# Sample-retention slots spread from four to eight, group-norm phase and its DMA triggers moved four slots later, and finer waits at the start of the branch projection

A Trainium2 kernel in raw Bass, reviewed for correctness before it was run.

## The reference

~~~python
import math
import jax, jax.numpy as jnp
from jax import lax
import numpy as np
D_MODEL = 2048
BATCH = 1
SEQ = 512
DEPTH = 1
DEC_BATCH = 8
DEC_SEQ = 8
PAST_LEN = 2048
PAGE_SIZE = 128
HEAD_DIM_A = 64
N_HEADS_A = D_MODEL // 128
N_KV_A = N_HEADS_A // 4
GROUP_A = N_HEADS_A // N_KV_A
WINDOW = 128
ATTN_BLOCK = 128
N_HEADS_R = 8
DK_R = D_MODEL // (4 * N_HEADS_R)
DV_R = 2 * DK_R
RET_CHUNK = 128
PEER_HEADS = 8
N_KEYS = 128
N_EXPERTS = N_KEYS * N_KEYS
PEER_TOPK = 16
D_KEY = 256
D_KEY_HALF = D_KEY // 2
PEER_BLOCK = 128
PLE_DIM = 256
ROPE_THETA = 10000.0
EPS = 1e-6
NEG_INF = -1e30
IN_SIZES = (N_HEADS_A * HEAD_DIM_A, N_KV_A * HEAD_DIM_A, N_KV_A * HEAD_DIM_A,
            N_HEADS_R * DK_R, N_HEADS_R * DK_R, N_HEADS_R * DV_R, N_HEADS_R * DV_R,
            D_MODEL, D_MODEL)
IN_COLS = sum(IN_SIZES)
kernel_name = "hybrid_swa_retention_peer_step"
def _rms_norm(x, g):
    xf = x.astype(jnp.float32)
    y = xf * lax.rsqrt(jnp.mean(xf * xf, axis=-1, keepdims=True) + EPS)
    return (y * g.astype(jnp.float32)).astype(x.dtype)
def _rope(x, pos):
    d = x.shape[-1]
    inv = ROPE_THETA ** (-jnp.arange(0, d, 2, dtype=jnp.float32) / d)
    ang = pos.astype(jnp.float32)[:, None] * inv[None, :]
    cos = jnp.cos(ang)[:, None, :]
    sin = jnp.sin(ang)[:, None, :]
    xf = x.astype(jnp.float32)
    x1, x2 = xf[..., : d // 2], xf[..., d // 2:]
    return jnp.concatenate([x1 * cos - x2 * sin, x2 * cos + x1 * sin], axis=-1).astype(x.dtype)
def _sink_window_attention(q, k, v, q_pos, k_pos, sinks):
    s = jnp.einsum('bnqkgd,bnskd->bnkgqs', q, k).astype(jnp.float32) * (q.shape[-1] ** -0.5)
    diff = q_pos[:, :, None] - k_pos[:, None, :]
    ok = (diff >= 0) & (diff <= WINDOW) & (k_pos[:, None, :] >= 0)
    s = jnp.where(ok[None, :, None, None], s, NEG_INF)
    sink = sinks.astype(jnp.float32)[None, None, :, :, None, None]
    m = jnp.maximum(s.max(axis=-1, keepdims=True), sink)
    e = jnp.exp(s - m)
    p = e / (e.sum(axis=-1, keepdims=True) + jnp.exp(sink - m))
    return jnp.einsum('bnkgqs,bnskd->bnqkgd', p.astype(v.dtype), v)
def _retention(q, k, v, s0):
    Bn, T, H, _ = q.shape
    dv = v.shape[-1]
    C = math.gcd(T, RET_CHUNK)
    NC = T // C
    log_g = jnp.log1p(-jnp.exp2(-5.0 - jnp.arange(H, dtype=jnp.float32)))
    i = jnp.arange(C, dtype=jnp.float32)
    diff = i[:, None] - i[None, :]
    intra = jnp.where(diff[None] >= 0, jnp.exp(jnp.maximum(diff, 0.0)[None] * log_g[:, None, None]), 0.0)
    cross = jnp.exp((i + 1.0)[:, None] * log_g[None, :])
    kdec = jnp.exp((C - 1.0 - i)[:, None] * log_g[None, :])
    cdec = jnp.exp(C * log_g)
    def to_chunks(a):
        return a.astype(jnp.float32).reshape(Bn, NC, C, H, a.shape[-1]).transpose(1, 0, 2, 3, 4)
    def step(s, qkv):
        qc, kc, vc = qkv
        att = jnp.einsum('bihd,bjhd->bhij', qc, kc) * intra[None]
        o = (jnp.einsum('bhij,bjhv->bihv', att, vc)
             + jnp.einsum('bihd,bhdv->bihv', qc, s) * cross[None, :, :, None])
        s = s * cdec[None, :, None, None] + jnp.einsum('bjhd,bjhv->bhdv', kc * kdec[None, :, :, None], vc)
        return s, o
    s_fin, o = lax.scan(step, s0.astype(jnp.float32), (to_chunks(q), to_chunks(k), to_chunks(v)))
    o = o.transpose(1, 0, 2, 3, 4).reshape(Bn, T, H, dv)
    return o, s_fin.astype(s0.dtype)
def _peer(h, w_query, sub_keys, u_tab, v_tab):
    T = h.shape[0]
    qry = (h @ w_query).reshape(T, PEER_HEADS, 2, D_KEY_HALF)
    sc = jnp.einsum('thpc,pnc->thpn', qry, sub_keys).astype(jnp.float32)
    top_s, top_i = lax.top_k(sc, PEER_TOPK)
    comb = (top_s[:, :, 0, :, None] + top_s[:, :, 1, None, :]).reshape(T, PEER_HEADS, PEER_TOPK * PEER_TOPK)
    cidx = (top_i[:, :, 0, :, None] * N_KEYS + top_i[:, :, 1, None, :]).reshape(T, PEER_HEADS, PEER_TOPK * PEER_TOPK)
    best_s, best_j = lax.top_k(comb, PEER_TOPK)
    eidx = jnp.take_along_axis(cidx, best_j, axis=-1)
    gate = jax.nn.softmax(best_s, axis=-1)
    nblk = -(-T // PEER_BLOCK)
    pad = nblk * PEER_BLOCK - T
    hp = jnp.pad(h, ((0, pad), (0, 0))).reshape(nblk, PEER_BLOCK, D_MODEL)
    ip = jnp.pad(eidx, ((0, pad), (0, 0), (0, 0))).reshape(nblk, PEER_BLOCK, PEER_HEADS, PEER_TOPK)
    gp = jnp.pad(gate, ((0, pad), (0, 0), (0, 0))).reshape(nblk, PEER_BLOCK, PEER_HEADS, PEER_TOPK)
    def blk(args):
        hb, ib, gb = args
        u = u_tab[ib]
        a = jnp.einsum('bd,bhkd->bhk', hb, u).astype(jnp.float32)
        a = jax.nn.gelu(a, approximate=False) * gb
        return jnp.einsum('bhk,bhkd->bd', a.astype(v_tab.dtype), v_tab[ib])
    out = lax.map(blk, (hp, ip, gp)).reshape(nblk * PEER_BLOCK, D_MODEL)[:T]
    return out.astype(h.dtype)
def _layer(x, pe, pos0, k_buf, v_buf, s0, ln1, w_in, sinks, ln_ret, w_br_a, w_br_r, w_o,
           ln2, w_query, sub_keys, peer_u, peer_v, ln_ple, w_ple_gate, w_ple_proj):
    Bn, T, _ = x.shape
    pos = pos0 + jnp.arange(T, dtype=jnp.int32)
    h = _rms_norm(x, ln1)
    offs = [sum(IN_SIZES[:j]) for j in range(1, len(IN_SIZES))]
    q_a, k_a, v_a, q_r, k_r, v_r, g_r, gate_a, gate_r = jnp.split(h @ w_in, offs, axis=-1)
    q_a = _rope(q_a.reshape(Bn, T, N_HEADS_A, HEAD_DIM_A), pos).reshape(Bn, T, N_KV_A, GROUP_A, HEAD_DIM_A)
    k_a = _rope(k_a.reshape(Bn, T, N_KV_A, HEAD_DIM_A), pos)
    v_a = v_a.reshape(Bn, T, N_KV_A, HEAD_DIM_A)
    if k_buf is None:
        NB = T // ATTN_BLOCK
        qb = q_a.reshape(Bn, NB, ATTN_BLOCK, N_KV_A, GROUP_A, HEAD_DIM_A)
        kb = k_a.reshape(Bn, NB, ATTN_BLOCK, N_KV_A, HEAD_DIM_A)
        vb = v_a.reshape(Bn, NB, ATTN_BLOCK, N_KV_A, HEAD_DIM_A)
        k_ctx = jnp.concatenate([jnp.concatenate([jnp.zeros_like(kb[:, :1]), kb[:, :-1]], axis=1), kb], axis=2)
        v_ctx = jnp.concatenate([jnp.concatenate([jnp.zeros_like(vb[:, :1]), vb[:, :-1]], axis=1), vb], axis=2)
        q_pos = pos.reshape(NB, ATTN_BLOCK)
        k_pos = q_pos[:, :1] - ATTN_BLOCK + jnp.arange(2 * ATTN_BLOCK, dtype=jnp.int32)[None, :]
        new_k, new_v = k_a[:, -WINDOW:], v_a[:, -WINDOW:]
    else:
        k_all = jnp.concatenate([k_buf.astype(k_a.dtype), k_a], axis=1)
        v_all = jnp.concatenate([v_buf.astype(v_a.dtype), v_a], axis=1)
        qb, k_ctx, v_ctx = q_a[:, None], k_all[:, None], v_all[:, None]
        q_pos = pos[None, :]
        k_pos = (pos0 - WINDOW + jnp.arange(WINDOW + T, dtype=jnp.int32))[None, :]
        new_k, new_v = k_all[:, -WINDOW:], v_all[:, -WINDOW:]
    o_a = _sink_window_attention(qb, k_ctx, v_ctx, q_pos, k_pos, sinks.reshape(N_KV_A, GROUP_A))
    br_a = o_a.reshape(Bn, T, N_HEADS_A * HEAD_DIM_A) @ w_br_a
    q_r = _rope(q_r.reshape(Bn, T, N_HEADS_R, DK_R), pos)
    k_r = _rope(k_r.reshape(Bn, T, N_HEADS_R, DK_R), pos) * (DK_R ** -0.5)
    v_r = v_r.reshape(Bn, T, N_HEADS_R, DV_R)
    o_r, s_new = _retention(q_r, k_r, v_r, s0)
    mu = o_r.mean(axis=-1, keepdims=True)
    var = jnp.mean((o_r - mu) ** 2, axis=-1, keepdims=True)
    o_r = (o_r - mu) * lax.rsqrt(var + EPS) * ln_ret.astype(jnp.float32).reshape(N_HEADS_R, DV_R)
    o_r = o_r.reshape(Bn, T, N_HEADS_R * DV_R).astype(x.dtype) * jax.nn.silu(g_r)
    br_r = o_r @ w_br_r
    x = x + (jax.nn.sigmoid(gate_a) * br_a + jax.nn.sigmoid(gate_r) * br_r) @ w_o
    h2 = _rms_norm(x, ln2)
    x = x + _peer(h2.reshape(Bn * T, D_MODEL), w_query, sub_keys, peer_u, peer_v).reshape(Bn, T, D_MODEL)
    x = x + jax.nn.sigmoid(_rms_norm(x, ln_ple) @ w_ple_gate) * (pe @ w_ple_proj)
    return x, new_k, new_v, s_new
def setup_inputs(seed: int = 0) -> dict:
    key = jax.random.key(seed)
    ks = jax.random.split(key, 24)
    f = jnp.float32
    nrm = lambda k, shape, s=1.0: jax.random.normal(k, shape, f) * s
    gain = lambda k, shape: 1.0 + 0.02 * jax.random.normal(k, shape, f)
    return {
        "x_prompt": nrm(ks[0], (BATCH, SEQ, D_MODEL)),
        "x_sample": nrm(ks[1], (DEC_BATCH, DEC_SEQ, D_MODEL)),
        "cache_k_win": nrm(ks[2], (DEPTH, DEC_BATCH, WINDOW, N_KV_A, HEAD_DIM_A)),
        "cache_v_win": nrm(ks[3], (DEPTH, DEC_BATCH, WINDOW, N_KV_A, HEAD_DIM_A)),
        "state_ret": nrm(ks[4], (DEPTH, DEC_BATCH, N_HEADS_R, DK_R, DV_R)),
        "p_prompt": nrm(ks[5], (DEPTH, BATCH, SEQ, PLE_DIM)),
        "p_sample": nrm(ks[6], (DEPTH, DEC_BATCH, DEC_SEQ, PLE_DIM)),
        "ln1": gain(ks[7], (DEPTH, D_MODEL)),
        "w_in": nrm(ks[8], (DEPTH, D_MODEL, IN_COLS), D_MODEL ** -0.5),
        "attn_sinks": nrm(ks[9], (DEPTH, N_HEADS_A), 0.5),
        "ln_ret": gain(ks[10], (DEPTH, N_HEADS_R * DV_R)),
        "w_branch_attn": nrm(ks[11], (DEPTH, N_HEADS_A * HEAD_DIM_A, D_MODEL), (N_HEADS_A * HEAD_DIM_A) ** -0.5),
        "w_branch_ret": nrm(ks[12], (DEPTH, N_HEADS_R * DV_R, D_MODEL), (N_HEADS_R * DV_R) ** -0.5),
        "w_out": nrm(ks[13], (DEPTH, D_MODEL, D_MODEL), D_MODEL ** -0.5),
        "ln2": gain(ks[14], (DEPTH, D_MODEL)),
        "w_peer_query": nrm(ks[15], (DEPTH, D_MODEL, PEER_HEADS * D_KEY), D_MODEL ** -0.5),
        "peer_sub_keys": nrm(ks[16], (DEPTH, 2, N_KEYS, D_KEY_HALF), D_KEY_HALF ** -0.5),
        "peer_u": nrm(ks[17], (DEPTH, N_EXPERTS, D_MODEL), D_MODEL ** -0.5),
        "peer_v": nrm(ks[18], (DEPTH, N_EXPERTS, D_MODEL), PEER_HEADS ** -0.5),
        "ln_ple": gain(ks[19], (DEPTH, D_MODEL)),
        "w_ple_gate": nrm(ks[20], (DEPTH, D_MODEL, D_MODEL), D_MODEL ** -0.5),
        "w_ple_proj": nrm(ks[21], (DEPTH, PLE_DIM, D_MODEL), PLE_DIM ** -0.5),
        "ln_final": gain(ks[22], (D_MODEL,)),
    }
def reference(x_prompt, x_sample, cache_k_win, cache_v_win, state_ret, p_prompt, p_sample,
              ln1, w_in, attn_sinks, ln_ret, w_branch_attn, w_branch_ret, w_out, ln2,
              w_peer_query, peer_sub_keys, peer_u, peer_v, ln_ple, w_ple_gate, w_ple_proj, ln_final):
    xp, xs = x_prompt, x_sample
    kp_l, vp_l, sp_l, ks_l, vs_l, ss_l = [], [], [], [], [], []
    for i in range(DEPTH):
        lw = (ln1[i], w_in[i], attn_sinks[i], ln_ret[i], w_branch_attn[i], w_branch_ret[i], w_out[i],
              ln2[i], w_peer_query[i], peer_sub_keys[i], peer_u[i], peer_v[i],
              ln_ple[i], w_ple_gate[i], w_ple_proj[i])
        s0 = jnp.zeros((xp.shape[0], N_HEADS_R, DK_R, DV_R), xp.dtype)
        xp, kp, vp, sp = _layer(xp, p_prompt[i], 0, None, None, s0, *lw)
        xs, kn, vn, sn = _layer(xs, p_sample[i], PAST_LEN, cache_k_win[i], cache_v_win[i], state_ret[i], *lw)
        kp_l.append(kp); vp_l.append(vp); sp_l.append(sp)
        ks_l.append(kn); vs_l.append(vn); ss_l.append(sn)
    y_prompt = _rms_norm(xp, ln_final)
    y_sample = _rms_norm(xs, ln_final)
    return (y_prompt, y_sample, jnp.stack(kp_l), jnp.stack(vp_l), jnp.stack(sp_l),
            jnp.stack(ks_l), jnp.stack(vs_l), jnp.stack(ss_l))
_drawn_inputs = setup_inputs
def setup_inputs(seed=0):
    import zlib
    import numpy as np
    out = dict(_drawn_inputs(seed))
    spreads = {}
    factors = {'attn_sinks': 31.979, 'ln_ret': 11.412, 'ln_ple': 200.0, 'ln_final': 22.543, 'ln2': 9.599}
    for name, (base, spread) in spreads.items():
        noise = np.random.default_rng([zlib.crc32(name.encode()), seed]).standard_normal(out[name].shape)
        drawn = base * np.exp(spread * noise) if base else spread * noise
        out[name] = __import__('jax').numpy.asarray(drawn.astype(out[name].dtype))
    for name, factor in factors.items():
        out[name] = (out[name] * factor).astype(out[name].dtype)
    return out
~~~

## The kernel before

This version passed the check below.

Parts that the change does not touch are left out, as marked.

~~~python
from contextlib import ExitStack, contextmanager
import numpy as np
import concourse.bass as bass
from concourse import mybir
F32 = mybir.dt.float32
F32R = mybir.dt.float32r
U32 = mybir.dt.uint32
ALU = mybir.AluOpType
ACT = mybir.ActivationFunctionType
AX = mybir.AxisListType
P = 128
D = 2048
KD = D // P
NP_TOK, NB_S, NS_S = 512, 8, 8
T = NP_TOK + NB_S * NS_S
TH = T // 2
TT = 5
ROWS = [P] * 4 + [T - 4 * P]
HA, KVA, DA = 16, 4, 64
HR, DKR, DVR = 8, 64, 128
PH, NK, TOPK = 8, 128, 16
PAST = 2048
EPS = 1e-6
QA, KA, VA, QR, KR, VR = 0, 8, 10, 12, 16, 20
N_FEAT = 28
ROPE = [*range(QA, KA + 2), *range(QR, KR + 4)]
VALUES = [VA, VA + 1, *range(VR, VR + 8)]
N_KEEP = 18
GR, GA, GB = 0, 8, 24
N_SPILL = 40
B_IN = 0
B_BR = B_IN + (N_FEAT + N_SPILL) * 2
B_O = B_BR + KD * 2
B_Q = B_O + KD * 2
B_U = B_Q + KD * 2
NCHUNK = NK
GRP = 4
NG = NCHUNK // GRP
GT = 32
NGT = T // GT
NPRE = NG
PRE = NPRE * GRP
TX = 32
TG = P + TX
GR_X = 5
NK_G = GR_X * TX
TD = T - TG
ND = TD // GT
UA = 24
UG = 4 * ND
B_PG = B_U + 2 * NCHUNK
N_BLOCKS = B_PG + 36
W_V = B_U + 2 * NCHUNK
NV = 8 * NG
SKIP = NV
A_IN, A_BR = 0, N_FEAT
A_O = A_BR + 2 * KD
A_Q = A_O + KD
A_PG = A_Q + KD
R_IN, R_U = 0, N_SPILL
R_PG = R_U + NCHUNK
SCALE = DA ** -0.5
N_H0 = 4
N_HF = 6
N_SLOT = 2 * N_SPILL
S_RET, S_SMP, S_MEAN, S_ROOT, S_PAIR = 42, 58, 62, 71, 72
def kept(f):
    return f if f < VA else KA + 2 + 2 * (f % 4) + (f >= KR)
def item(s, first, n):
    return s - first if 0 <= s - first < n else None
class Chain:
    def __init__(self, eng, sem):
        self.eng, self.sem, self.n, self.loops = eng, sem, 0, []
    def did(self, ins):
        ins.then_inc(self.sem, 1)
        self.n += 1
    def wait(self, back=0):
        v = self.n - back
        for reg, per in self.loops:
            v = reg * per + v
        self.eng.wait_ge(self.sem, v)
    @contextmanager
    def loop(self, count, per):
        with self.eng.Fori(0, count) as i:
            start = self.n
            self.loops.append((i, per))
# ... lines 87 to 97 left out
def build(nc, d, o):
    ctx = ExitStack()
    with ctx:
        base = (nc.sbuf_base + 63) // 64 * 64
        limit = base + nc.sbuf_bytes_remaining - 64
        def at(name, shape, dt, offset):
            size = 4
            for s in shape[1:]:
                size *= s
            assert offset % 4 == 0 and base + offset + size <= limit, (name, offset, size, limit - base)
            return nc.alloc_sbuf_tensor_at(name, shape, dt, offset=base + offset)
        def run(start, *items):
# ... lines 110 to 117 left out
        TB = T * 4
# ... lines 119 to 202 left out
        v_rows = nc.dram_tensor("v_rows", (NK * NK, D), F32, kind="Internal").ap()
# ... lines 204 to 214 left out
        PS = ctx.enter_context(nc.psum_tensor("PS", [P, 8, 512], F32))
        def ring_a(t):
            return PS[:, 2 * (t % 2):2 * (t % 2) + 2, 0:TH]
        def ring_f(t):
            return PS[:, 2 * t:2 * t + 2, 0:TH] if t < 4 else ring_a(t)
        def ring_b(t):
            return PS[:, 4 + 2 * (t % 2):6 + 2 * (t % 2), 0:TH]
        names = """raw0 raw1 hi lo used free_a free_b vt const ones x0 x1 x2 x3 x4 x5 x6 x7 x_again s0 s0_out gn0 gn1 gab0 gab1 gin0 gin1
# ... lines 223 to 225 left out
            rt_mm rt_at rt_qx rt_o rt_of rt_sf ro_c st_mm st_at st_kb st_o st_of st_s st_sf
            gn_h gn_mu gn_dd gn_q gn_v gn_vv gn_rt gn_rs gn_b gn_s gn_x gn_hi gn_done gsig
            tabf tabr tabn smalls ck0 ck1 cv0 cv1
            oah oab m_done sc_mm sc_f ft_x ft_e ft_g tr_g trf_g oh g_mm g_ev gat ahi a_rdy pas asp0 asp1 gl0 gl1
            v_raw0 v_raw1 v_raw2 v_raw3 v_hi v_lo v_used v_free relaid index el0 el1 row0 row1 row2 row3 row4
            a_sel axpy gx_t gx sqd ssq summed sgm xl yd""".split()
        S = {n: ctx.enter_context(nc.semaphore("s_" + n)) for n in names}
        s_raw = [S["raw0"], S["raw1"]]
# ... lines 234 to 236 left out
        def _(sp):
# ... lines 238 to 271 left out
            def values(g, loops=(), more=True):
                bl = [(r, 8 * n) for r, n in loops]
                for j in range(8):
                    if more and j == 0:
                        sp.wait_ge(S["gat"], at_step(GRP * (g + 1), [(r, GRP * n) for r, n in loops]))
                        gated_inputs(g + 2, g % 2, loops)
# ... lines 278 to 302 left out
        def _(pool):
# ... lines 304 to 340 left out
            def states(t):
                pool.dma_start(s0[t][:], d["state"][:, t]).then_inc(S["s0"], 16)
            def new_state(t):
                pool.wait_ge(S["st_sf"], 2 * t + 2)
                pool.dma_start(o["s_smp"][:, t], s0[t][:]).then_inc(S["s0_out"], 16)
            def gates(p):
                for h in (2 * p, 2 * p + 1):
                    pool.dma_start(gn_g[p % 2][:, h % 2], d["spill"][GR + h]).then_inc(S[f"gn{p % 2}"], 16)
            def oa_low(h):
                pool.wait_ge(S["oah"], h + 1)
                nc.gpsimd.tensor_tensor(oa_lo[:, h], o_a[:, h], oa_hi[:, h].bitcast(F32), ALU.subtract
                                        ).then_inc(S["oab"], 1)
            for t in range(N_SPILL):
# ... lines 354 to 360 left out
                    if b < 4:
                        keys(b + 4)
                    cached(b + 2)
                    if b < 4:
                        keys(b + 5)
                    cached(b + 3)
                if t == 19:
                    pool.wait_ge(S["bs_mm"], NB_S)
                    pool.wait_ge(S["kv_out"], 32)
                    states(0)
                    pool.dma_start(intra_s[:], d["intra_s"]).then_inc(S["tabn"], 16)
                    pool.wait_ge(S["bs_t"], NB_S)
                    states(1)
                    pool.wait_ge(S["bs_o"], NB_S)
                    states(2)
                    pool.wait_ge(S["bs_m"], NB_S)
                    states(3)
                if t == 28:
                    pool.wait_ge(S["rt_sf"], 16)
                    pool.dma_start(o["s_pr"], s_prompt[:]).then_inc(S["sp_out"], 16)
                    new_state(0)
                    new_state(1)
                if t == 29:
                    new_state(2)
                    new_state(3)
                if t == 31:
                    pool.wait_ge(S["s0_out"], 64)
                    for u in range(2):
                        pool.wait_ge(S[f"spill{u}"], 16 * 4)
                    gates(0)
                    gates(1)
                if 31 <= t < 35:
                    oa_low(2 * (t - 31))
                    oa_low(2 * (t - 31) + 1)
                if t in (35, 36):
                    pool.wait_ge(S["gn_x"], 2 * (t - 34))
                    gates(t - 33)
            for u in range(2):
                pool.wait_ge(S[f"spill{u}"], 16 * (N_SPILL // 2))
            pool.wait_ge(S["gn_rs"], 1)
            pool.wait_ge(S["gn_b"], HR)
            for u in range(2):
                for r in range(2):
                    pool.dma_start(g_ab[:, u, r], d["spill"][u + (GA if r == 0 else GB)]).then_inc(S[f"gab{u}"], 16)
            with pool.Fori(1, KD // 2) as i:
                for u in range(2):
                    pool.wait_ge(S["m_done"], i * 2 + (u - 1))
                    for r in range(2):
                        pool.dma_start(g_ab[:, u, r], d["spill"][i * 2 + (u + (GA if r == 0 else GB))]
                                       ).then_inc(S[f"gab{u}"], 16)
            pool.wait_ge(s_used, B_O)
            pool.dma_start(x[:], d["xT"]).then_inc(S["x_again"], 16)
            def split(b, loops=()):
                pool.wait_ge(s_hi, at_step(b + 1, loops))
                nc.gpsimd.tensor_tensor(wlo[:, b % 2], raw[:, b % 2], whi[:, b % 2].bitcast(F32), ALU.subtract
                                        ).then_inc(s_lo, 1)
            def put(t, loops=(), per=1, more=True):
# ... lines 418 to 482 left out
        def _(act):
# ... lines 484 to 587 left out
            def retained(n):
                c, t = n // 4, n % 4
                act.wait_ge(S["rt_o"], n + 1)
                nc.scalar.activation(o_r[:, 2 * t:2 * t + 2, c * P:(c + 1) * P], PS[:, 2:4, 0:P],
                                     ACT.Copy).then_inc(S["ro_c"], 1)
            def retained_s(t):
                act.wait_ge(S["st_o"], t + 1)
                nc.scalar.activation(o_r[:, 2 * t:2 * t + 2, NP_TOK:T], PS[:, 2, 0:P].rearrange(
# ... lines 596 to 608 left out
            def or_high(h):
                act.wait_ge(S["gn_x"], h + 1)
                nc.scalar.activation(or_hi[:, h], o_r[:, h], ACT.Copy).then_inc(S["gn_hi"], 1)
            for s in range(N_SLOT):
# ... lines 613 to 616 left out
                elif s < 32 + NB_S:
                    exps_s(s - 32)
                h = item(s, S_MEAN, HR)
                if h is not None:
                    squared(h)
                    oa_high(h)
                if s == S_ROOT:
                    act.wait_ge(S["gn_vv"], 1)
                    nc.scalar.activation(gn_root[0:HR], gn_var[0:HR], ACT.Sqrt).then_inc(S["gn_rt"], 1)
                    swish(0)
                if s and s % 2 == 0:
                    spilled(s // 2 - 1)
                if s >= 16:
                    relay(s // 2 - 8, 2 + s % 2)
                if s == 0:
                    values_turned(len(VALUES) - 1)
                elif s < 33:
                    copy_pt(s - 1)
                elif s < 33 + NB_S:
                    copy_pts(s - 33)
                n = item(s, S_RET, 16)
                if n is not None:
                    retained(n)
                t = item(s, S_SMP, 4)
                if t is not None:
                    retained_s(t)
                p = item(s, S_PAIR, HR // 2)
                if p is not None:
                    for h in (2 * p, 2 * p + 1):
                        or_high(h)
                    if p < HR // 2 - 1:
                        swish(p + 1)
            split(B_BR + 1)
            spilled(N_SPILL - 1)
            def weights(b0, n, loops=()):
                with act.Fori(0, n) as j:
                    split(b0, [*loops, (j, 2)])
                    split(b0 + 1, [*loops, (j, 2)])
            with act.Fori(0, KD // 2) as j:
                for u in range(2):
                    act.wait_ge(S[f"gab{u}"], j * 32 + 32)
                    nc.scalar.activation(g_ab[:, u], g_ab[:, u], ACT.Sigmoid).then_inc(S["gsig"], 1)
                    split(B_BR + 2 * u + 2, [(j, 4)])
                    relay(j * 2 + u, 4)
                    split(B_BR + 2 * u + 3, [(j, 4)])
            for j in range(KD):
# ... lines 663 to 761 left out
            def values(g, loops=(), more=True):
                for j in range(8):
                    if more or j < 5:
                        value_high(8 * g + j + 3, loops)
                    if more and j in (0, 2, 4, 5):
                        high(GRP * (g + 1) + (j + 1) // 2, loops, g > 0 and j == 0)
            values(0)
            with act.Fori(0, (NG - 2) // 2) as i:
# ... lines 770 to 799 left out
            def squared_and_weighed(t):
                act.wait_ge(S["pas"], t + 1)
                square(3, t)
                act.wait_ge(S["sqd"], 3 * KD + t + 1)
                nc.scalar.activation(x[:, t], x[:, t], ACT.Copy, scale=lns[:, 3, t:t + 1]).then_inc(S["xl"], 1)
            for t in range(KD):
                if 0 < t < KD - 1:
# ... lines 807 to 817 left out
        def _(dve):
# ... lines 819 to 828 left out
            def inverse_root(rstd=rstd, rms_m=rms_m, b=None):
                ch.did(v.reciprocal(rstd[:], rstd[:]))
                if b is not None:
                    split(b)
                ch.wait()
# ... lines 834 to 1017 left out
            def state(n):
# ... lines 1019 to 1021 left out
                else:
# ... lines 1023 to 1025 left out
                    dve.wait_ge(S["ro_c"], n + 1)
                    dst = o_r[:, 2 * t:2 * t + 2, c * P:(c + 1) * P]
                    v.tensor_tensor(dst, dst, PS[:, 2:4, P:2 * P], ALU.add).then_inc(S["rt_of"], 1)
            def retained_s(t):
                if t < 2:
                    dve.wait_ge(S["rt_o"], 16)
                else:
                    dve.wait_ge(S["st_o"], t - 1)
                v.tensor_tensor(qx[:, t % 2, 0:64], feat[:, kept(QR + t), NP_TOK:T], cross[:, t, P:P + 64], ALU.mult
                                ).then_inc(S["rt_qx"], 1)
                dve.wait_ge(S["st_mm"], t + 1)
                v.tensor_tensor(att[0:64, t % 2, :, 0:64], PS[0:64, 0:2, 0:64], intra_s[0:64, 2 * t:2 * t + 2],
                                ALU.mult).then_inc(S["st_at"], 1)
                if t:
                    dve.wait_ge(S["st_s"], 2 * t)
                for u in range(2):
                    h = 2 * t + u
                    v.tensor_tensor(kb[0:64, u], k_tok[0:64, 4, h].unsqueeze(1).broadcast_to([64, NB_S, DKR]),
                                    mkd[0:64, h].unsqueeze(2).broadcast_to([64, NB_S, DKR]), ALU.mult
                                    ).then_inc(S["st_kb"], 1)
            def state_s(t):
                dve.wait_ge(S["ro_c"], 16 + t + 1)
                dst = o_r[:, 2 * t:2 * t + 2, NP_TOK:T]
                v.tensor_tensor(dst, dst, PS[:, 2:4, P:P + 64], ALU.add).then_inc(S["st_of"], 1)
                for q in range(2):
                    dve.wait_ge(S["st_s"], 2 * t + q + 1)
                    st = s0[t][:, 4 * q:4 * q + 4]
                    v.scalar_tensor_tensor(st, st, cdec[:, 1, t:t + 1],
                                           PS[:, q, :].rearrange("p (b v) -> p b v", b=4),
                                           ALU.mult, ALU.add).then_inc(S["st_sf"], 1)
            def heads():
                dve.wait_ge(S["sp_out"], 16)
                dve.wait_ge(S["st_o"], 4)
                for h in range(HR):
                    v.tensor_scalar(head_h[:, h], iota[:, 0:HR], float(h), None, ALU.is_equal).then_inc(S["gn_h"], 1)
                v.tensor_copy(pick_h[:], ident[0:HR, 0:HR].unsqueeze(2).broadcast_to([HR, HR, P])
                              ).then_inc(S["gn_h"], 1)
            def centred(h):
                dve.wait_ge(S["gn_mu"], h + 1)
                v.scalar_tensor_tensor(halves(o_r[:, h]), PS[:, 0:2, 0:TH], -1.0 / DVR, halves(o_r[:, h]),
                                       ALU.mult, ALU.add).then_inc(S["gn_dd"], 1)
            def roots():
                dve.wait_ge(S["gn_v"], HR)
                dve.wait_ge(S["s0_out"], 64)
                v.tensor_scalar(halves(gn_var[0:HR]), PS[0:HR, 2:4, 0:TH], 1.0 / DVR, EPS, ALU.mult, ALU.add
# ... lines 1071 to 1080 left out
            def scaled(p):
# ... lines 1082 to 1088 left out
                for h in pair:
                    ch.wait(back=1 - h % 2)
                    v.tensor_tensor(o_r[:, h], o_r[:, h], gn_g[p % 2][:, h % 2], ALU.mult).then_inc(S["gn_x"], 1)
                for h in pair:
                    dve.wait_ge(S["gn_hi"], h + 1)
                    v.tensor_tensor(or_lo[:, h], o_r[:, h], or_hi[:, h].bitcast(F32), ALU.subtract
                                    ).then_inc(S["gn_done"], 1)
            dve.wait_ge(S["rope"], len(ROPE))
            for p in range(2):
                ch.did(v.tensor_copy(qs[:, :, p].rearrange("p b (g s) -> p g b s", g=4),
                                     feat[:, QA + 4 * p:QA + 4 * p + 4, NP_TOK:T].rearrange(
                                         "p g (b s) -> p g b s", b=NB_S)))
            dve.wait_ge(S["as_e"], 2)
            for s in range(N_SLOT):
                if s < 32:
                    a_mask(s)
                elif s < 32 + NB_S:
                    if s == 32:
                        dve.wait_ge(S["smalls"], 48)
                    b_mask(s - 32)
                n = item(s, S_RET, 16)
                if n is not None:
                    if n == 0:
                        dve.wait_ge(S["tabn"], 48)
                    retained(n)
                t = item(s, S_SMP, 4)
                if t is not None:
                    retained_s(t)
                h = item(s, S_MEAN, HR)
                if h is not None:
                    if h == 0:
                        heads()
                    centred(h)
                if s == S_ROOT:
                    roots()
                if s:
                    split(2 * N_FEAT + s + 1)
                if s < 32:
                    a_prob(s)
                elif s < 32 + NB_S:
                    b_prob(s - 32)
                if 2 <= s < 34:
                    a_out(s - 2)
                elif 34 <= s < 34 + NB_S:
                    b_out(s - 34)
                if n is not None:
                    state(n)
                if t is not None:
                    state_s(t)
                p = item(s, S_PAIR, HR // 2)
                if p is not None:
                    scaled(p)
            split(B_BR + 1)
            with ch.loop(KD // 2, 4) as i:
                for u in range(2):
                    dve.wait_ge(S["gsig"], i * 2 + (u + 1))
                    for r in range(2):
                        b = B_BR + 2 * u + r
                        split(b + 2, [(i, 4)])
                        v.tensor_tensor(halves(br_t[:, r]), ring_a(r), halves(g_ab[:, u, r]), ALU.mult
                                        ).then_inc(s_free_a, 1)
                    dve.wait_ge(s_free_a, i * 4 + (A_BR + 2 * u + 2))
                    ch.did(v.tensor_tensor(br_t[:, 2], br_t[:, 0], br_t[:, 1], ALU.add))
                    ch.wait()
                    hi_lo(br_t[:, 2], h_hi[:, i * 2 + u], h_lo[:, i * 2 + u]).then_inc(S["m_done"], 1)
                    dve.wait_ge(S["m_done"], i * 2 + (u + 1))
            dve.wait_ge(S["x_again"], 16)
            def add_output(j):
                dve.wait_ge(s_used, B_O + 2 * j + 2)
                xt = halves(x[:, j])
                v.tensor_tensor(xt, xt, ring_a(j), ALU.add).then_inc(s_free_a, 1)
            for j in range(KD - 1):
                split(B_O + 2 * j + 2)
# ... lines 1162 to 1180 left out
            def query(t, loops=()):
# ... lines 1182 to 1187 left out
                dve.wait_ge(s_used, at_step(B_Q + 2 * t + 2, bl))
                v.tensor_tensor(halves(qf[:, t % 2]), ring_a(t), halves(rstd[:]), ALU.mult).then_inc(s_free_a, 1)
            def settled():
                ch.wait()
# ... lines 1192 to 1319 left out
            def gate_out(b, n, loops=()):
                u = b % 2
                if n == 0 and b >= 2:
                    dve.wait_ge(S[f"gput{u}"], at_step(16 * (b // 2), [(r, 16) for r in loops]))
                both = PS[:, 2 * (n % 2):2 * (n % 2) + 2].rearrange("p b (q r i) -> p (b q) i r", q=2, r=2)
# ... lines 1325 to 1399 left out
            def values(g, loops=(), more=True):
                bl = [(r, 8 * n) for r, n in loops]
                fl = [(r, KD * n) for r, n in loops]
                steps = [(g, i) for i in range(GR_X if not more else GR_X - 1)]
                if g:
                    steps = [(g - 1, GR_X - 1), *steps]
                turns = (0, 0, 1, 2, 3, 4) if not more else (4, 5, 6, 7) if g == 0 else (1, 2, 3, 6, 7)
                if g:
                    dve.wait_ge(S["v_free"], at_step(KD * g, fl))
                if g:
                    picked(g, loops)
                for j in range(8):
# ... lines 1412 to 1415 left out
                    if more or j < 5:
                        value_low(8 * g + j + 3, loops)
                    if more and j in (1, 3, 5, 6):
                        low(GRP * (g + 1) + j // 2, loops)
                    if more and j in (0, 2, 4, 5):
                        product(GRP * (g + 1) + (j + 1) // 2, loops)
                    if g == 0 and j == 3:
                        picked(g, loops)
                    for turn, (round, i) in zip(turns, steps):
                        if turn == j:
                            axpy(round, i, loops)
                    if not more and j >= 5:
                        if j == 5:
                            for q in range(2):
# ... lines 1430 to 1450 left out
            def projected(n):
# ... lines 1452 to 1454 left out
                else:
                    dve.wait_ge(s_used, B_PG + q + 1)
                v.tensor_copy(halves(proj[:, n]), ring_a(n)).then_inc(s_free_a, 1)
            def low_part(k):
                dve.wait_ge(S["hhi"], 4 * KD + k + 1)
# ... lines 1460 to 1475 left out
            for n in range(KD):
                projected(n)
                if n >= 3 and n % 2 == 1:
                    low_part((n - 3) // 2)
                if n in (5, 9, 13):
# ... lines 1481 to 1487 left out
            def ple(t, loops=(), more=True):
                bl, tl = [(r, 4) for r in loops], [(r, 2) for r in loops]
                more = more and (t > 0 or loops)
                if more:
                    split(B_PG + 6 + 2 * t, bl)
# ... lines 1493 to 1507 left out
            for k in range(KD):
                dve.wait_ge(S["xl"], k + 1)
                v.tensor_tensor(x[:, k], x[:, k], rstd2[:], ALU.mult).then_inc(S["yd"], 1)
        @block.tensor
        def _(pe):
            mm = nc.tensor.matmul
            def tile(dst, w, slot_k, xh, xl, ks, first, last, at=0):
                slot, m, kt = slot_k
                wh = whi[:, slot].rearrange("p (m k) c -> p m k c", k=kt)
                wl = wlo[:, slot].rearrange("p (m k) c -> p m k c", k=kt)
                for n, k in enumerate(ks):
                    for r, (w, xx) in enumerate(((wh, xh), (wh, xl), (wl, xh))):
                        for a in range(2):
                            ins = mm(dst[:, a], w[:, m, at + n], xx[:, k, a * TH:(a + 1) * TH],
                                     start=first and n == 0 and r == 0,
                                     stop=last and n == len(ks) - 1 and r == 2)
                return ins
            def full_tile(dst, b, xh, xl, loops=(), h0=None):
                for s in range(2):
                    pe.wait_ge(s_lo, at_step(b + s + 1, loops))
                    if h0 is not None:
                        for k in range(8):
                            pe.wait_ge(S["h_done"], h0 + 8 * s + k + 1)
                            ins = tile(dst, None, ((b + s) % 2, 0, 8), xh, xl, [8 * s + k], s + k == 0,
                                       s * k == 7, at=k)
                        ins.then_inc(s_used, 1)
                        continue
                    tile(dst, None, ((b + s) % 2, 0, 8), xh, xl, range(8 * s, 8 * s + 8), s == 0, s == 1
                         ).then_inc(s_used, 1)
            def counted_tile(dst, b):
# ... lines 1538 to 1582 left out
            for t in range(N_H0 + 1, N_FEAT):
                pe.wait_ge(s_free_a, t - 1)
                pe.wait_ge(s_lo, 2 * t + 1)
                if t == N_H0 + 1:
                    for k in range(8):
                        pe.wait_ge(S["h_done"], KD + k + 1)
                        ins = tile(ring_a(t), None, (0, 0, 8), h_hi, h_lo, [k], k == 0, False, at=k)
                    ins.then_inc(s_used, 1)
                else:
                    tile(ring_a(t), None, (0, 0, 8), h_hi, h_lo, range(8), True, False).then_inc(s_used, 1)
                if KR <= t - 2 < VR:
                    keys_over(t - 2 - KR)
# ... lines 1595 to 1597 left out
                if t == N_H0 + 1:
                    for k in range(8, KD):
                        pe.wait_ge(S["h_done"], KD + k + 1)
                        ins = tile(ring_a(t), None, (1, 0, 8), h_hi, h_lo, [k], False, k == KD - 1, at=k - 8)
                    ins.then_inc(s_used, 1)
                else:
                    tile(ring_a(t), None, (1, 0, 8), h_hi, h_lo, range(8, KD), False, True).then_inc(s_used, 1)
            def a_scores(n):
                t, c = n // 4, n % 4
# ... lines 1607 to 1696 left out
            def r_out(n):
# ... lines 1698 to 1713 left out
                ins.then_inc(S["rt_o"], 1)
            def s_scores(t):
                if t:
                    pe.wait_ge(S["st_sf"], 2 * t)
# ... lines 1718 to 1723 left out
                             start=True, stop=True)
                ins.then_inc(S["st_mm"], 1)
            def s_out(t):
                pe.wait_ge(S["rt_qx"], 16 + t + 1)
                pe.wait_ge(S["s0"], 64)
                pe.wait_ge(S["st_at"], t + 1)
                pe.wait_ge(S["ro_c"], 16 + t)
                if t:
                    pe.wait_ge(S["st_of"], t)
                else:
                    pe.wait_ge(S["rt_of"], 12)
                for u in range(2):
                    r = slice(64 * u, 64 * u + 64)
                    for b in range(NB_S):
                        mm(PS[:, 2 + u, P + 8 * b:P + 8 + 8 * b], s0[t][r, b], qx[r, t % 2, 8 * b:8 * b + 8],
                           start=True, stop=True)
                for u in range(2):
                    ins = mm(PS[:, 2, 64 * u:64 * u + 64], vr_tok[0:64, 4, 2 * t + u], att[0:64, t % 2, u, 0:64],
                             start=True, stop=True)
                ins.then_inc(S["st_o"], 1)
                pe.wait_ge(S["st_kb"], 2 * t + 2)
                for q in range(2):
                    for u in range(2):
                        for b in range(4):
                            ins = mm(PS[64 * u:64 * u + 64, q, b * P:(b + 1) * P], kb[0:64, u, 4 * q + b],
                                     vr_tok[0:64, 4, 2 * t + u], start=True, stop=True)
                    ins.then_inc(S["st_s"], 1)
            def means(h):
                if h:
                    pe.wait_ge(S["gn_dd"], h)
                else:
                    pe.wait_ge(S["ro_c"], 20)
                    pe.wait_ge(S["st_of"], 4)
                    pe.wait_ge(S["st_sf"], 8)
                for a in range(2):
                    ins = mm(PS[:, a, 0:TH], ones[:], o_r[:, h, a * TH:(a + 1) * TH], start=True, stop=True)
                ins.then_inc(S["gn_mu"], 1)
            def variances(h):
                pe.wait_ge(S["gn_q"], h + 1)
                if h == 0:
                    pe.wait_ge(S["gn_h"], HR + 1)
                for a in range(2):
                    ins = mm(PS[0:HR, 2 + a, 0:TH], head_h[:, h], gn_sq[:, h % 2, a * TH:(a + 1) * TH],
                             start=h == 0, stop=h == HR - 1)
                ins.then_inc(S["gn_v"], 1)
            def spread(h):
                if h < 2:
                    pe.wait_ge(S["gn_rs"], 1)
                else:
                    pe.wait_ge(S["gn_x"], h - h % 2)
                for a in range(2):
                    ins = mm(PS[:, 2 * (h % 2) + a, 0:TH], pick_h[:, h], gn_root[0:HR, a * TH:(a + 1) * TH],
                             start=True, stop=True)
                ins.then_inc(S["gn_b"], 1)
            for s in range(N_SLOT):
                t, b = s // 2, 2 * N_FEAT + s
                if s < 32:
                    a_scores(s)
                elif s < 32 + NB_S:
                    b_scores(s - 32)
                n, e = item(s, S_RET, 16), item(s, S_SMP, 4)
                h, p = item(s, S_MEAN, HR + 1), item(s, S_PAIR, HR // 2)
                if n is not None:
                    r_scores(n)
                if e is not None:
                    s_scores(e)
                if h is not None and h < HR:
                    means(h)
                if p is not None:
                    spread(2 * p)
                    spread(2 * p + 1)
                if s == 0:
                    pe.wait_ge(S["trf_v"], 2 * len(VALUES) - 2)
                if s == 2:
                    pe.wait_ge(S["trf_k"], 8)
                if s % 2 == 0 and t >= 2:
                    pe.wait_ge(s_free_b, t - 1)
                pe.wait_ge(s_lo, b + 1)
                tile(ring_b(t), None, (s % 2, 0, 8), h_hi, h_lo, range(8 * (s % 2), 8 * (s % 2) + 4), s % 2 == 0, False)
                if s == 0:
                    values_over(VALUES[-1])
                if 1 <= s < 33:
                    a_turn(s - 1)
                elif 33 <= s < 33 + NB_S:
                    b_turn(s - 33)
                if 2 <= s < 34:
                    a_values(s - 2)
                elif 34 <= s < 34 + NB_S:
                    b_values(s - 34)
                if n is not None:
                    r_out(n)
                if e is not None:
                    s_out(e)
                if h:
                    variances(h - 1)
                tile(ring_b(t), None, (s % 2, 0, 8), h_hi, h_lo, range(8 * (s % 2) + 4, 8 * (s % 2) + 8), False,
                     s % 2 == 1, at=4).then_inc(s_used, 1)
            pe.wait_ge(S["oab"], 8)
            pe.wait_ge(S["gn_done"], HR)
            for m in range(2):
                for r, (xh, xl) in enumerate(((oa_hi, oa_lo), (or_hi, or_lo))):
                    b = B_BR + 2 * m + r
                    pe.wait_ge(s_free_a, A_BR + 2 * m + r - 1)
                    pe.wait_ge(s_lo, b + 1)
                    tile(ring_a(r), None, (r, 0, 8), xh, xl, range(8), True, True).then_inc(s_used, 1)
            with pe.Fori(2, KD) as m:
                for r, (xh, xl) in enumerate(((oa_hi, oa_lo), (or_hi, or_lo))):
                    pe.wait_ge(s_free_a, m * 2 + (A_BR + r - 1))
                    pe.wait_ge(s_lo, m * 2 + (B_BR + r + 1))
                    tile(ring_a(r), None, (r, 0, 8), xh, xl, range(8), True, True).then_inc(s_used, 1)
            pe.wait_ge(s_free_a, A_O - 1)
            for s in range(2):
                pe.wait_ge(s_lo, B_O + s + 1)
                for k in range(8):
                    pe.wait_ge(S["m_done"], 8 * s + k + 1)
                    ins = tile(ring_a(0), None, (s, 0, 8), h_hi, h_lo, [8 * s + k], s + k == 0, s * k == 7, at=k)
                ins.then_inc(s_used, 1)
            pe.wait_ge(s_free_a, A_O)
            full_tile(ring_a(1), B_O + 2, h_hi, h_lo)
            with pe.Fori(1, KD // 2 - 1) as i:
                for u in range(2):
                    pe.wait_ge(s_free_a, i * 2 + (A_O + u - 1))
                    full_tile(ring_a(u), B_O + 2 * u, h_hi, h_lo, [(i, 4)])
            pe.wait_ge(s_free_a, A_O + KD - 3)
            full_tile(ring_a(0), B_Q - 4, h_hi, h_lo)
            pe.wait_ge(s_free_a, A_O + KD - 2)
            counted_tile(ring_a(1), B_Q - 2)
            def query(t, loops=()):
                pe.wait_ge(s_free_a, at_step(A_Q + t - 1, [(r, 2) for r in loops]))
                if t == 0:
                    for s in range(2):
                        pe.wait_ge(s_lo, B_Q + s + 1)
                        for k in range(8):
                            pe.wait_ge(S["h_done"], 2 * KD + 8 * s + k + 1)
                            ins = tile(ring_a(0), None, (s, 0, 8), h_hi, h_lo, [8 * s + k], s + k == 0, s * k == 7,
                                       at=k)
                        ins.then_inc(s_used, 1)
                        if s == 0:
                            summed_squares(1, 4)
                elif t == KD - 1:
                    counted_tile(ring_a(t), B_Q + 2 * t)
                else:
                    full_tile(ring_a(t), B_Q + 2 * t, h_hi, h_lo, [(r, 4) for r in loops])
            def scores(t, loops=(), bank=6):
                l2 = [(r, 2) for r in loops]
# ... lines 1869 to 1928 left out
            def values(g, loops=()):
# ... lines 1930 to 1932 left out
                for j in range(8):
# ... lines 1934 to 1937 left out
                    for m in range(2):
# ... lines 1939 to 1943 left out
                        for k in range(GRP):
                            for r, (w, xx) in enumerate(((wh, a_hi), (wh, a_lo), (wl, a_hi))):
                                ins = mm(PS[:, f % 8, 0:TD], w[:, m, k], xx[:, par, k],
                                         start=k + r == 0, stop=k == GRP - 1 and r == 2)
                        ins.then_inc(S["v_used" if m else "vt"], 1)
            values(0)
# ... lines 1950 to 1969 left out
            for q in range(4):
                pe.wait_ge(s_lo, B_PG + q + 1)
                for m in range(4):
                    pe.wait_ge(s_free_a, A_PG + 4 * q + m - 1)
                    if q == 0 and m == 1:
                        pe.wait_ge(S["gx"], 9)
                    tile(ring_a(m), None, (q % 2, m, 2), p_hi, p_lo, range(2), True, True
                         ).then_inc(S["vt"] if m < 3 else s_used, 1)
            full_tile(ring_b(0), B_PG + 4, h_hi, h_lo, h0=4 * KD)
# ... lines 1979 to 1991 left out
def _tables():
# ... lines 1993 to 2003 left out
    t["iota"] = np.tile(np.arange(P, dtype=f), (P, 1))
    inv = (10000.0 ** (-np.arange(0, DA, 2) / DA)).astype(f)
    pos = np.concatenate([np.arange(NP_TOK), PAST + np.tile(np.arange(NS_S), NB_S)]).astype(f)
    ang = (pos[None, :] * inv[:, None]).astype(f)
    t["cos"] = np.tile(np.cos(ang), (4, 1)).astype(f)
    t["sin"] = np.tile(np.sin(ang), (4, 1)).astype(f)
# ... lines 2010 to 2024 left out
    step = np.concatenate([np.arange(P), np.tile(np.arange(NS_S), NB_S)]).astype(f) + f(1)
# ... lines 2026 to 2033 left out
def _lay(w, kt, mt):
    K, M = w.shape
    a = w.reshape(K // (P * kt), kt, P, M // (P * mt), mt, P)
    return a.transpose(3, 0, 2, 4, 1, 5).reshape(-1, P, mt * kt * P)
def kernel(**inputs):
# ... lines 2039 to 2061 left out
    arrays = dict(
# ... lines 2063 to 2065 left out
        sink_q=np.tile(sinks[heads].reshape(1, 8, 2), (P, 1, 1)), sink_r=np.repeat(sinks, 8)[:, None],
# ... lines 2067 to 2076 left out
    for n, a in arrays.items():
        d[n] = nc.dram_tensor("in_" + n, a.shape, mybir.dt.from_np(a.dtype), kind="ExternalInput").ap()
    for n, s in outs.items():
        o[n] = nc.dram_tensor("out_" + n, s, F32, kind="ExternalOutput").ap()
    d["spill"] = nc.dram_tensor("spill_scr", (N_SPILL, P, T), F32, kind="Internal").ap()
    d["asp"] = nc.dram_tensor("act_scr", (PRE, P, T), F32, kind="Internal").ap()
    d["g_scr"] = nc.dram_tensor("gate_scr", (NGT, P, NK, GT), F32, kind="Internal").ap()
# ... lines 2084 to 2097 left out
~~~

## The change

The sample part of the retention used to do scores, outputs and the state update of one head pair inside a single slot of the 80-slot spill schedule. The change gives each pair two slots, with outputs in the even one and the state update in the odd one, so the engines wait less on each other. The mean, root and pair phases and the GpSimd triggers for new states, gates and low parts move later to match. The first branch-projection tile that reads the retention output now starts head by head as its low parts arrive.

~~~diff
--- before.py
+++ after.py
@@ -62,9 +62,9 @@
 SCALE = DA ** -0.5
 N_H0 = 4
 N_HF = 6
 N_SLOT = 2 * N_SPILL
-S_RET, S_SMP, S_MEAN, S_ROOT, S_PAIR = 42, 58, 62, 71, 72
+S_RET, S_SMP, S_MEAN, S_ROOT, S_PAIR = 42, 58, 66, 75, 76
 def kept(f):
     return f if f < VA else KA + 2 + 2 * (f % 4) + (f >= KR)
 def item(s, first, n):
     return s - first if 0 <= s - first < n else None
@@ -377,25 +377,22 @@
                     states(3)
                 if t == 28:
                     pool.wait_ge(S["rt_sf"], 16)
                     pool.dma_start(o["s_pr"], s_prompt[:]).then_inc(S["sp_out"], 16)
-                    new_state(0)
-                    new_state(1)
-                if t == 29:
-                    new_state(2)
-                    new_state(3)
-                if t == 31:
+                if 29 <= t < 33:
+                    new_state(t - 29)
+                if t == 33:
                     pool.wait_ge(S["s0_out"], 64)
                     for u in range(2):
                         pool.wait_ge(S[f"spill{u}"], 16 * 4)
                     gates(0)
                     gates(1)
-                if 31 <= t < 35:
-                    oa_low(2 * (t - 31))
-                    oa_low(2 * (t - 31) + 1)
-                if t in (35, 36):
-                    pool.wait_ge(S["gn_x"], 2 * (t - 34))
-                    gates(t - 33)
+                if 33 <= t < 37:
+                    oa_low(2 * (t - 33))
+                    oa_low(2 * (t - 33) + 1)
+                if t in (37, 38):
+                    pool.wait_ge(S["gn_x"], 2 * (t - 36))
+                    gates(t - 35)
             for u in range(2):
                 pool.wait_ge(S[f"spill{u}"], 16 * (N_SPILL // 2))
             pool.wait_ge(S["gn_rs"], 1)
             pool.wait_ge(S["gn_b"], HR)
@@ -636,11 +633,11 @@
                     copy_pts(s - 33)
                 n = item(s, S_RET, 16)
                 if n is not None:
                     retained(n)
-                t = item(s, S_SMP, 4)
-                if t is not None:
-                    retained_s(t)
+                e = item(s, S_SMP, 8)
+                if e is not None and e % 2 == 0:
+                    retained_s(e // 2)
                 p = item(s, S_PAIR, HR // 2)
                 if p is not None:
                     for h in (2 * p, 2 * p + 1):
                         or_high(h)
@@ -1042,12 +1039,13 @@
                     h = 2 * t + u
                     v.tensor_tensor(kb[0:64, u], k_tok[0:64, 4, h].unsqueeze(1).broadcast_to([64, NB_S, DKR]),
                                     mkd[0:64, h].unsqueeze(2).broadcast_to([64, NB_S, DKR]), ALU.mult
                                     ).then_inc(S["st_kb"], 1)
-            def state_s(t):
+            def output_s(t):
                 dve.wait_ge(S["ro_c"], 16 + t + 1)
                 dst = o_r[:, 2 * t:2 * t + 2, NP_TOK:T]
                 v.tensor_tensor(dst, dst, PS[:, 2:4, P:P + 64], ALU.add).then_inc(S["st_of"], 1)
+            def state_s(t):
                 for q in range(2):
                     dve.wait_ge(S["st_s"], 2 * t + q + 1)
                     st = s0[t][:, 4 * q:4 * q + 4]
                     v.scalar_tensor_tensor(st, st, cdec[:, 1, t:t + 1],
@@ -1110,11 +1108,11 @@
                 if n is not None:
                     if n == 0:
                         dve.wait_ge(S["tabn"], 48)
                     retained(n)
-                t = item(s, S_SMP, 4)
-                if t is not None:
-                    retained_s(t)
+                e = item(s, S_SMP, 8)
+                if e is not None and e % 2 == 0:
+                    retained_s(e // 2)
                 h = item(s, S_MEAN, HR)
                 if h is not None:
                     if h == 0:
                         heads()
@@ -1132,10 +1130,10 @@
                 elif 34 <= s < 34 + NB_S:
                     b_out(s - 34)
                 if n is not None:
                     state(n)
-                if t is not None:
-                    state_s(t)
+                if e is not None:
+                    (state_s if e % 2 else output_s)(e // 2)
                 p = item(s, S_PAIR, HR // 2)
                 if p is not None:
                     scaled(p)
             split(B_BR + 1)
@@ -1740,8 +1738,9 @@
                 for u in range(2):
                     ins = mm(PS[:, 2, 64 * u:64 * u + 64], vr_tok[0:64, 4, 2 * t + u], att[0:64, t % 2, u, 0:64],
                              start=True, stop=True)
                 ins.then_inc(S["st_o"], 1)
+            def s_states(t):
                 pe.wait_ge(S["st_kb"], 2 * t + 2)
                 for q in range(2):
                     for u in range(2):
                         for b in range(4):
@@ -1780,14 +1779,14 @@
                 if s < 32:
                     a_scores(s)
                 elif s < 32 + NB_S:
                     b_scores(s - 32)
-                n, e = item(s, S_RET, 16), item(s, S_SMP, 4)
+                n, e = item(s, S_RET, 16), item(s, S_SMP, 8)
                 h, p = item(s, S_MEAN, HR + 1), item(s, S_PAIR, HR // 2)
                 if n is not None:
                     r_scores(n)
-                if e is not None:
-                    s_scores(e)
+                if e is not None and e % 2 == 0:
+                    s_scores(e // 2)
                 if h is not None and h < HR:
                     means(h)
                 if p is not None:
                     spread(2 * p)
@@ -1812,21 +1811,27 @@
                     b_values(s - 34)
                 if n is not None:
                     r_out(n)
                 if e is not None:
-                    s_out(e)
+                    (s_states if e % 2 else s_out)(e // 2)
                 if h:
                     variances(h - 1)
                 tile(ring_b(t), None, (s % 2, 0, 8), h_hi, h_lo, range(8 * (s % 2) + 4, 8 * (s % 2) + 8), False,
                      s % 2 == 1, at=4).then_inc(s_used, 1)
             pe.wait_ge(S["oab"], 8)
-            pe.wait_ge(S["gn_done"], HR)
+            pe.wait_ge(S["gn_x"], HR)
             for m in range(2):
                 for r, (xh, xl) in enumerate(((oa_hi, oa_lo), (or_hi, or_lo))):
                     b = B_BR + 2 * m + r
                     pe.wait_ge(s_free_a, A_BR + 2 * m + r - 1)
                     pe.wait_ge(s_lo, b + 1)
-                    tile(ring_a(r), None, (r, 0, 8), xh, xl, range(8), True, True).then_inc(s_used, 1)
+                    if m == 0 and r == 1:
+                        for h in range(HR):
+                            pe.wait_ge(S["gn_done"], h + 1)
+                            ins = tile(ring_a(r), None, (r, 0, 8), xh, xl, [h], h == 0, h == HR - 1, at=h)
+                    else:
+                        ins = tile(ring_a(r), None, (r, 0, 8), xh, xl, range(8), True, True)
+                    ins.then_inc(s_used, 1)
             with pe.Fori(2, KD) as m:
                 for r, (xh, xl) in enumerate(((oa_hi, oa_lo), (or_hi, or_lo))):
                     pe.wait_ge(s_free_a, m * 2 + (A_BR + r - 1))
                     pe.wait_ge(s_lo, m * 2 + (B_BR + r + 1))
~~~

## The check

The check is the build for the chip, then a run in the instruction-level simulator with its race detector on. The run must end, and the outputs must be finite and agree with the reference within bounds. The ways it can end:

A. it passes
B. a data race: two accesses to the same memory (SBUF, PSUM or DRAM) that nothing orders, a PSUM bank conflict among them
C. a semaphore race: a wait that different increments can meet, or an increment or clear that is not ordered with a wait and can change what the wait sees
D. deadlock or hang: instructions wait on each other for ever, whether the build finds the cycle, the simulator stops, or the run times out
E. NaN or inf turns up in an output or on the way
F. wrong values: finite, but they differ from the reference by more than the check allows
G. a read of memory that was never written or still holds another tile's data, or an access out of bounds
H. the build refuses the kernel: no space, an operand or instruction that the hardware rules do not allow, or a check of the builder such as low-precision accumulation
I. the chip stops the program with an error

## The review, before the run

**Slot ranges.** `S_SMP` with 8 items covers 58–65. Means take 66–73 and the PE's ninth item, `variances(7)`, is in 74. The root is at 75 and pairs are at 76–79. `N_SLOT` is 80, so the last pair fits exactly and no item is dropped.

**Banks 0 and 1 in the sample phase.**
- `s_scores(t)` in slot 58+2t waits `st_sf >= 2*t`. DVE supplies that from `state_s(t-1)` in slot 57+2t.
- `s_states(t)` overwrites the scores in slot 59+2t. The PE has already waited `st_at >= t+1` in `s_out(t)`, and it waits `st_kb >= 2*t+2` itself.
- Nothing else uses banks 0–3 between the two slots. `ring_b` stays in banks 4–7, and the retention chunks end at slot 57.

**Banks 2 and 3.** `s_out(t)` waits `ro_c >= 16+t` and `st_of >= t`. `output_s(t)` waits for ACT's `ro_c`, so ACT and DVE do not read bank 2 together. `means(0)` waits `ro_c` 20, `st_of` 4 and `st_sf` 8, all reached by slot 65.

**SBUF reuse.**
- `qx` and `att` halves are guarded by `st_o >= t-1`.
- `kb` is guarded by `st_s >= 2*t`, signalled in slot 57+2t before DVE needs it in 58+2t.
- `s0[t]` is updated in place only after `st_s`, which follows the PE's reads of it.
- `heads()` still comes after `state_s(3)` in DVE order.

**GpSimd triggers.** The visible calls place `spilled(t)` at ACT slot 2t+2.
- `new_state(k)` at t=29+k follows slot 60+2k, and its state is finished in 59+2k.
- `s0_out` reaches 64 from t=32; it is awaited at t=33 and by `roots()` in slot 75.
- Gates, `oa_low` and the `gn_x` waits all move by two iterations, matching the four-slot shift.
- `swish(3)` in ACT slot 78 needs `gates(3)` at t=38. That needs `spilled(38)`, which is earlier in the same ACT slot, and `gn_x` 4 from DVE slot 77. There is no cycle.

**Pair phase at the end.** In slot 79, `spread(6)` needs `gn_x` 6 from slot 78. `scaled(3)` needs `swish(3)` from slot 78. `or_high(7)` needs `gn_x` 8. DVE's `split` of block 136 precedes `scaled(3)`, so the PE has its next weights without a circular wait.

**Branch projection.** `gn_x >= 8` replaces `gn_done >= 8` as the guard for reusing banks 0–3. `ch.wait(back=1 - h % 2)` should place each `gn_x` product after the PSUM read of its spread. `or_hi` and `or_lo` are read head by head after `gn_done >= h+1`, and DVE waits `gn_hi` before each low part. `start` is set only at h=0 and `stop` only at h=7; `at=h` picks the matching weight block. `s_used` still rises once per tile, and m=1 follows a wait of 8.

**Numerics and uninitialised reads.** The same operations run on the same operands, and no buffer is new.

**Least trusted place.** The hand-placed aliases are not shown. Previously `scaled(3)` ran in slot 75, so every low-part subtraction preceded the last spill. Now `g_ab` is loaded after the last spill, `gn_rs` and `gn_b >= 8`, but not after `gn_done` 8. ACT's order (`or_high(7)`, then `spilled(39)`) still puts the load after `gn_x` 8. It would race only if `g_ab` overlaid `o_r`, `or_hi` or `or_lo`. The explicit waits name the root and spread buffers, which suggests `g_ab` overlays those instead.

A second hidden risk is `squared(0)` or `oa_high(0)`. Each runs before `spilled(32)` in ACT slot 66. A wait on `s0_out` 64 there would deadlock against `new_state(3)` at t=32. The visible `s0_out` waits are only in `roots()` and before the gates, so this is unlikely.

Chances: A 86, B 5, C 1, D 4, E 0.5, F 2, G 1, H 0.3, I 0.2.

Forecast: A

## The result

The version passed the check. It also gave the right result on a Trainium2 chip.

## An earlier try

An earlier version of this change failed with a data race:

~~~text
PsumBankConflict: PSUM bank conflict (core 0): PE WRITE(PS) and the earlier DVE READ(PS) both use PSUM bank 0, partitions 0-31, and nothing orders them: the earlier instruction is DVE instruction #816 and engine PE is only synchronized with DVE instructions through #815. Two engines may not access one 2048-byte PSUM bank within the same 32-partition quadrant at the same time, reads included and whether or not their bytes overlap (here partitions 0-127 on DVE and 0-127 on PE): the bank is one single-ported RAM per partition and the hardware does not arbitrate. On trn2 the NEFF runs to completion and NRT reports TRAINIUM_NC_ERROR_TYPE_PSUM_COLLISION (NRT_EXEC_COMPLETED_WITH_ERR, code 1004), a colliding read can return corrupted data and a colliding Activation or DVE write is mostly dropped; measured for every pairing of a PE write, an Activation read or write and a DVE read or write in one block, clean across quadrants and across banks. Order the two with a semaphore wait, or put them on different banks. (neuron-cc's scheduler fences such pairs, in a pass concourse does not run; Tile serializes the accesses to each PSUM bank.)
[cut]
~~~

From that version to this one:

~~~diff
--- before.py
+++ after.py
@@ -1812,18 +1812,19 @@
                 if n is not None:
                     r_out(n)
                 if e is not None:
                     (s_states if e % 2 else s_out)(e // 2)
                 if h:
                     variances(h - 1)
                 tile(ring_b(t), None, (s % 2, 0, 8), h_hi, h_lo, range(8 * (s % 2) + 4, 8 * (s % 2) + 8), False,
                      s % 2 == 1, at=4).then_inc(s_used, 1)
             pe.wait_ge(S["oab"], 8)
+            pe.wait_ge(S["gn_x"], HR)
             for m in range(2):
                 for r, (xh, xl) in enumerate(((oa_hi, oa_lo), (or_hi, or_lo))):
                     b = B_BR + 2 * m + r
                     pe.wait_ge(s_free_a, A_BR + 2 * m + r - 1)
                     pe.wait_ge(s_lo, b + 1)
                     if m == 0 and r == 1:
                         for h in range(HR):
                             pe.wait_ge(S["gn_done"], h + 1)
                             ins = tile(ring_a(r), None, (r, 0, 8), xh, xl, [h], h == 0, h == HR - 1, at=h)
~~~

## Which parts matter

Each of these was run through the same check:

- the change without its part at lines 66 to 386 (from `S_RET, S_SMP, S_MEAN, S_ROOT, S_PAIR = 42, 58, 62, 71, 72`) of the kernel before: deadlocked ("DeadlockException: Deadlock detected! / simulate(): machine quiescent with 20 timeline(s) still parked — deadlock: /   core 0 I-16146: parked on SemWait { wait: SyncWait { sync_type: semaphore, id: 174, ant_name: Some("s_ro_c"), wait_mode: sem_ge_imm, wait_value: Some(20), wait_reg: None }, receive_overhead_ns: 12 }")
- the change without its part at lines 392 to 642 (from `if 31 <= t < 35:`) of the kernel before: deadlocked ("DeadlockException: Deadlock detected! / simulate(): machine quiescent with 26 timeline(s) still parked — deadlock: /   core 0 I-16142: parked on DeviceAcquire { device: Engine { engine: PE, component: WAIT_STAGE }, role: OTHER, parts: DeviceParts { mask: 65535, mode: 0 } }")
- the change without its part at lines 1816 to 1828 (from `s_out(e)`) of the kernel before: was refused by the build ("IndexError: list index out of range /   line 2083, in kernel: build(nc, d, o) /   line 1509, in build: @block.tensor")

## Why

The check passed and the chip gave the right result. An earlier try and three partial reversals show which places carried the risk.

**Banks 0–3 at the hand-over to the branch projection.** The PE's first branch tile writes `ring_a(0)`, banks 0 and 1. `spread(6)` put its result in the same banks, and DVE's `scaled(3)` still consumes it.

- The old `pe.wait_ge(S["gn_done"], HR)` guarded both the operands and the banks. The new per-head `gn_done` waits sit only in the `m == 0 and r == 1` tile, so they cannot guard the `r == 0` tile before them.
- The earlier try had no other guard and failed with "PE WRITE(PS) and the earlier DVE READ(PS) both use PSUM bank 0".
- The code fits the message. DVE's `split(2 * N_FEAT + s + 1)` in slot 79 makes block 56+79+1 = 136 = `B_BR`, directly before `scaled(3)`. The PE's `s_lo` wait therefore orders it after that split and not after the reads that follow.
- `pe.wait_ge(S["gn_x"], HR)` closes the gap. The `gn_x` product follows `ch.wait(back=1 - h % 2)`. It asks for less than `gn_done`, because the low parts need not be finished.

**Start of the means.** `means(0)` waits `ro_c` 20, `st_of` 4 and `st_sf` 8. The sample work now fills slots 58–65, so `S_MEAN` 66 puts these waits after their sources.

The run without the part at lines 66 to 386 kept the old slot constants, `S_MEAN` 62 among them, and the old GpSimd slots for `new_state` and the first gates. It deadlocked, and the message shows a wait on `s_ro_c`, value 20.

- In PE order, slot 62 runs `means(0)` before `s_out(2)`, and `s_out(3)` is in slot 64.
- In ACT order, `retained_s(2)` in slot 62 waits `st_o` 3 and stands before `retained_s(3)`.
- So the PE waits for ACT to bring `ro_c` from 18 to 20, and ACT cannot raise it without an `st_o` that the PE would signal only after that wait.
- `output_s(3)` on DVE also waits for 20, but DVE stops earlier, at `st_o` 4 in `heads()`.

**The slots on ACT.** `retained_s(e // 2)` in even slots matches the PE's `s_out(e // 2)`. The run without lines 392 to 642 put ACT back on slots 58–61 and also restored the old GpSimd slots for `oa_low` and the late gates. It deadlocked, and the message names no semaphore.

The ACT half alone seems enough, if ACT's omitted lines split block 56+s+1 in slot s as DVE does.

- In ACT order, `retained_s(2)` in slot 60 waits `st_o` 3, before slot 61 makes the high part of block 118.
- In PE order, slot 62 waits for block 118's low part before `s_out(2)` signals `st_o` 3.

**Calls on the PE.** Without lines 1816 to 1828, `s_out(e)` would be called with e up to 7, and the branch projection keeps its old waits. The refusal, "IndexError: list index out of range", fits `s0[t]` with four states. It says nothing about ordering.

**Split of the state update.** `s_states(t)` overwrites banks 0–1 after its own `st_kb` wait and after the `st_at` wait in `s_out(t)`. The next `s_scores` waits `st_sf >= 2*t`. Dropping any of these was not run.

**Last spill slots.** `gates(3)` at t=38 needs `gn_x` 4 from DVE slot 77. `swish(3)` is in ACT slot 78, so the order closes.

No smaller shift of the means was run; by the code, `means(0)` in slot 65 would wait `st_sf` 8 ahead of `s_states(3)` in the same slot, which must come first. The evidence does not settle which half of the second reversal stalls first, how hand-placed buffers alias in the omitted lines, or how much time is saved.

## On a chip

A simulator pass leaves open what real engine timing does. The Trainium skill's page "PSUM — Partial Sum Buffer" says the hardware does not arbitrate colliding PSUM accesses and colliding reads mostly get wrong data. Here the version also gave the right result on a Trainium2 chip, though nothing shown says how many runs that covers.

## The review in hindsight

The review forecast A and was right. The deciding step was reading the new wait as a bank guard and not only as a data guard: "`gn_x >= 8` replaces `gn_done >= 8` as the guard for reusing banks 0–3." The earlier try, which lacked exactly that wait, raced on bank 0.

Its slot arithmetic also held. It placed `means(0)` after `ro_c` 20, `st_of` 4 and `st_sf` 8, "all reached by slot 65". The first reversal left the means at slot 62 and parked on `s_ro_c` at 20.

One weakness is in emphasis. The review named hidden aliases of `g_ab` as the least trusted place. The runs shown found trouble in the bank hand-over and the slot alignment, most of which the visible code shows. It also passed over why ACT's `retained_s` has to move with the PE's `s_out`. The alignment of ACT's `retained_s` slots gets no line of its own, and the second reversal, which includes that piece, deadlocked.

Its statement that `ch.wait(back=1 - h % 2)` "should place" the product after the PSUM read rests on omitted lines. The clean race check supports it.

## What to carry to other kernels

When one coarse wait is replaced by finer ones, list everything the old wait ordered: operands, and also the PSUM banks being reused. Finer waits on a later tile do not protect the banks of an earlier tile.

When a phase is stretched over more slots, move every engine's matching calls with it, and every later phase that waits on it or reuses its buffers. Then check that no wait stands in an engine's order before the work that must satisfy it.
